# Dummy matmuls added to the TensorE stream between the router phase and the first expert

A Trainium2 kernel in raw Bass, reviewed for correctness before it was run.

## The reference

~~~python
import math
import jax
import jax.numpy as jnp
from jax import lax
import numpy as np
D_MODEL = 1024
BATCH = 1
SEQ = 512
DEPTH = 1
DEC_BATCH = 8
DEC_SEQ = 1
PAST_LEN = 2048
PAGE_SIZE = 128
N_META = 16
M_HEADS = 4
M_DK = D_MODEL // (2 * M_HEADS)
M_DV = D_MODEL // (2 * M_HEADS)
M_WIDTH = M_HEADS * M_DV
M_CHUNK = 64
A_HD = 64
A_HEADS = D_MODEL // (2 * A_HD)
A_KV_HEADS = 2
A_GROUP = A_HEADS // A_KV_HEADS
A_WIDTH = A_HEADS * A_HD
WINDOW = 128
A_BLOCK = 128
MIX_WIDTH = M_WIDTH + A_WIDTH
REL_BUCKETS = 32
REL_MAX_DIST = 128
N_EXPERTS = 32
TOP_K = 4
D_FF = D_MODEL
SWIGLU_LIMIT = 7.0
SWIGLU_ALPHA = 1.702
MOE_BLOCK = 256
DN_ALPHA = (2.0 * DEPTH) ** 0.25
DN_BETA = (8.0 * DEPTH) ** -0.25
LN_EPS = 1e-5
IN_WIDTHS = (M_HEADS * M_DK, M_HEADS * M_DK, M_WIDTH, M_WIDTH, M_HEADS, M_HEADS,
             A_WIDTH, A_KV_HEADS * A_HD, A_KV_HEADS * A_HD)
N_IN = sum(IN_WIDTHS)
F32 = jnp.float32
kernel_name = 'hymba_mlstm_swa_moe_decode_step'
def layer_norm(x, g, b):
    xf = x.astype(F32)
    mu = jnp.mean(xf, -1, keepdims=True)
    var = jnp.mean(jnp.square(xf - mu), -1, keepdims=True)
    return ((xf - mu) * lax.rsqrt(var + LN_EPS) * g.astype(F32) + b.astype(F32)).astype(x.dtype)
def rms_norm(x, g):
    xf = x.astype(F32)
    r = lax.rsqrt(jnp.mean(jnp.square(xf), -1, keepdims=True) + LN_EPS)
    return (xf * r * g.astype(F32)).astype(x.dtype)
def rel_bucket(dist):
    exact = REL_BUCKETS // 2
    d = jnp.maximum(dist, 0)
    log_b = exact + (jnp.log(jnp.maximum(d, 1).astype(F32) / exact)
                     / math.log(REL_MAX_DIST / exact) * (REL_BUCKETS - exact)).astype(jnp.int32)
    return jnp.where(d < exact, d, jnp.minimum(log_b, REL_BUCKETS - 1))
def rel_bias_heads(rel_table, dist):
    b = rel_table.astype(F32)[rel_bucket(dist)]
    return jnp.moveaxis(b, -1, 0).reshape(A_KV_HEADS, A_GROUP, *dist.shape)
def sink_softmax(s, sinks):
    sk = sinks.astype(F32).reshape(A_KV_HEADS, A_GROUP, 1)
    m = jnp.maximum(jnp.max(s, -1), sk)
    p = jnp.exp(s - m[..., None])
    return p / (jnp.sum(p, -1) + jnp.exp(sk - m))[..., None]
def split_projections(x, w_in, b_i, b_f):
    B, L, _ = x.shape
    proj = x @ w_in
    pts = [int(p) for p in np.cumsum(IN_WIDTHS)[:-1]]
    qm, km, vm, om, im, fm, qa, ka, va = jnp.split(proj, pts, axis=-1)
    heads = lambda a, h: a.reshape(B, L, h, -1)
    t = lambda a: jnp.swapaxes(a, 1, 2).astype(F32)
    q_m = t(heads(qm, M_HEADS))
    k_m = t(heads(km, M_HEADS)) * (M_DK ** -0.5)
    v_m = t(heads(vm, M_HEADS))
    ig = t(im + b_i)
    lf = jax.nn.log_sigmoid(t(fm + b_f))
    att_in = (heads(qa, A_HEADS), heads(ka, A_KV_HEADS), heads(va, A_KV_HEADS))
    return (q_m, k_m, v_m, ig, lf), om, att_in
def mlstm_chunk(carry, inp):
    C, n, m = carry
    q, k, v, ig, lf = inp
    L = q.shape[2]
    b = jnp.cumsum(lf, axis=-1)
    causal = jnp.tril(jnp.ones((L, L), bool))
    D = jnp.where(causal, b[..., :, None] - b[..., None, :] + ig[..., None, :], -jnp.inf)
    inter = b + m[..., None]
    m_t = jnp.maximum(inter, jnp.max(D, -1))
    w_inter = jnp.exp(inter - m_t)
    S = jnp.einsum('bhtd,bhsd->bhts', q, k) * jnp.exp(D - m_t[..., None])
    num = w_inter[..., None] * jnp.einsum('bhvd,bhtd->bhtv', C, q) + jnp.einsum('bhts,bhsv->bhtv', S, v)
    den = w_inter * jnp.einsum('bhd,bhtd->bht', n, q) + jnp.sum(S, -1)
    h = num / jnp.maximum(jnp.abs(den), jnp.exp(-m_t))[..., None]
    bL = b[..., -1]
    g = ig + bL[..., None] - b
    m_new = jnp.maximum(bL + m, jnp.max(g, -1))
    a = jnp.exp(bL + m - m_new)
    wg = jnp.exp(g - m_new[..., None])
    C_new = a[..., None, None] * C + jnp.einsum('bhs,bhsv,bhsd->bhvd', wg, v, k)
    n_new = a[..., None] * n + jnp.einsum('bhs,bhsd->bhd', wg, k)
    return (C_new, n_new, m_new), h
def mlstm_prompt(q, k, v, ig, lf):
    B, H, L, _ = q.shape
    init = (jnp.zeros((B, H, M_DV, M_DK), F32), jnp.zeros((B, H, M_DK), F32), jnp.zeros((B, H), F32))
    st, h_meta = mlstm_chunk(init, tuple(a[:, :, :N_META] for a in (q, k, v, ig, lf)))
    nc = (L - N_META) // M_CHUNK
    def to_chunks(a):
        a = a[:, :, N_META:]
        return jnp.moveaxis(a.reshape(B, H, nc, M_CHUNK, *a.shape[3:]), 2, 0)
    st, h_rest = lax.scan(mlstm_chunk, st, tuple(to_chunks(a) for a in (q, k, v, ig, lf)))
    h_rest = jnp.moveaxis(h_rest, 0, 2).reshape(B, H, nc * M_CHUNK, M_DV)
    return jnp.concatenate([h_meta, h_rest], axis=2), st
def swa_prompt(q, k, v, sinks, rel_table):
    B, L = q.shape[:2]
    pad = (-N_META) % A_BLOCK
    nq = (L + pad) // A_BLOCK
    qb = jnp.pad(q.astype(F32), ((0, 0), (pad, 0), (0, 0), (0, 0))).reshape(
        B, nq, A_BLOCK, A_KV_HEADS, A_GROUP, A_HD)
    def key_blocks(a):
        a = jnp.pad(a.astype(F32), ((0, 0), (pad + A_BLOCK, 0), (0, 0), (0, 0))).reshape(
            B, nq + 1, A_BLOCK, A_KV_HEADS, A_HD)
        return jnp.concatenate([a[:, :-1], a[:, 1:]], axis=2)
    kb, vb = key_blocks(k), key_blocks(v)
    r = jnp.arange(A_BLOCK)
    c = jnp.arange(2 * A_BLOCK)
    dist = r[:, None] + A_BLOCK - c[None, :]
    kpos = (jnp.arange(nq)[:, None] - 1) * A_BLOCK - pad + c[None, :]
    valid = ((dist >= 0) & (dist < WINDOW))[None] & (kpos >= 0)[:, None, :]
    s = jnp.einsum('bnqhgd,bnkhd->bnhgqk', qb, kb) * (A_HD ** -0.5) + rel_bias_heads(rel_table, dist)
    s = jnp.where(valid[None, :, None, None], s, -jnp.inf)
    p = sink_softmax(s, sinks)
    o = jnp.einsum('bnhgqk,bnkhd->bnqhgd', p, vb).reshape(B, nq * A_BLOCK, A_WIDTH)
    return o[:, pad:].astype(q.dtype)
def swa_sample(q, k, v, cache_k, cache_v, sinks, rel_table):
    B, S = q.shape[:2]
    kk = jnp.concatenate([cache_k, k.astype(cache_k.dtype)], axis=1)
    vv = jnp.concatenate([cache_v, v.astype(cache_v.dtype)], axis=1)
    qpos = PAST_LEN + jnp.arange(S)
    kpos = jnp.concatenate([PAST_LEN - WINDOW + jnp.arange(WINDOW), PAST_LEN + jnp.arange(S)])
    dist = qpos[:, None] - kpos[None, :]
    valid = (dist >= 0) & (dist < WINDOW)
    qg = q.reshape(B, S, A_KV_HEADS, A_GROUP, A_HD).astype(F32)
    s = jnp.einsum('bqhgd,bkhd->bhgqk', qg, kk.astype(F32)) * (A_HD ** -0.5) + rel_bias_heads(rel_table, dist)
    s = jnp.where(valid, s, -jnp.inf)
    p = sink_softmax(s, sinks)
    o = jnp.einsum('bhgqk,bkhd->bqhgd', p, vv.astype(F32)).reshape(B, S, A_WIDTH)
    return o.astype(q.dtype), kk[:, -WINDOW:], vv[:, -WINDOW:]
def merge_groups(h_m, o_m, att, g_m, g_a, w_out):
    B, H, L, _ = h_m.shape
    hm = jnp.swapaxes(h_m, 1, 2).reshape(B, L, M_WIDTH).astype(o_m.dtype) * jax.nn.sigmoid(o_m)
    y = jnp.concatenate([rms_norm(hm, g_m), rms_norm(att, g_a)], axis=-1)
    return y @ w_out
def moe_ffn(x, w_router, b_router, w1, b1, w2, b2):
    xf = x.reshape(-1, D_MODEL)
    T = xf.shape[0]
    logits = (xf @ w_router + b_router).astype(F32)
    top_v, top_i = lax.top_k(logits, TOP_K)
    gates = jax.nn.softmax(top_v, axis=-1)
    A = T * TOP_K
    blk = max(8, min(MOE_BLOCK, A // N_EXPERTS))
    nb = -(-A // blk) + N_EXPERTS
    e_flat = top_i.reshape(-1)
    tok_flat = jnp.repeat(jnp.arange(T, dtype=jnp.int32), TOP_K)
    g_flat = gates.reshape(-1)
    order = jnp.argsort(e_flat, stable=True)
    e_s, tok_s, g_s = e_flat[order], tok_flat[order], g_flat[order]
    counts = jnp.bincount(e_flat, length=N_EXPERTS)
    starts = jnp.cumsum(counts) - counts
    padded = (counts + blk - 1) // blk * blk
    pends = jnp.cumsum(padded)
    dest = (pends - padded)[e_s] + jnp.arange(A) - starts[e_s]
    rows = nb * blk
    row_tok = jnp.full((rows,), T, jnp.int32).at[dest].set(tok_s)
    row_gate = jnp.zeros((rows,), F32).at[dest].set(g_s)
    blk_exp = jnp.minimum(jnp.searchsorted(pends, jnp.arange(nb) * blk, side='right'), N_EXPERTS - 1)
    def run_block(args):
        toks, gate, e = args
        xb = xf[jnp.minimum(toks, T - 1)]
        h = xb @ w1[e] + b1[e]
        x_glu = jnp.minimum(h[:, 0::2], SWIGLU_LIMIT)
        x_lin = jnp.clip(h[:, 1::2], -SWIGLU_LIMIT, SWIGLU_LIMIT)
        a = x_glu * jax.nn.sigmoid(SWIGLU_ALPHA * x_glu) * (x_lin + 1.0)
        y = a @ w2[e] + b2[e]
        return y.astype(F32) * gate[:, None]
    ys = lax.map(run_block, (row_tok.reshape(nb, blk), row_gate.reshape(nb, blk), blk_exp))
    out = jax.ops.segment_sum(ys.reshape(rows, D_MODEL), row_tok, num_segments=T + 1)[:T]
    return out.reshape(x.shape).astype(x.dtype)
def setup_inputs(seed: int = 0) -> dict:
    key = jax.random.key(seed)
    ks = jax.random.split(key, 26)
    nrm = lambda k, shape, scale: jax.random.normal(k, shape, F32) * scale
    return {
        'x_prompt': nrm(ks[0], (BATCH, SEQ, D_MODEL), 1.0),
        'x_sample': nrm(ks[1], (DEC_BATCH, DEC_SEQ, D_MODEL), 1.0),
        'cache_swa_k': nrm(ks[2], (DEPTH, DEC_BATCH, WINDOW, A_KV_HEADS, A_HD), 1.0),
        'cache_swa_v': nrm(ks[3], (DEPTH, DEC_BATCH, WINDOW, A_KV_HEADS, A_HD), 1.0),
        'state_mlstm_C': nrm(ks[4], (DEPTH, DEC_BATCH, M_HEADS, M_DV, M_DK), 0.5),
        'state_mlstm_n': nrm(ks[5], (DEPTH, DEC_BATCH, M_HEADS, M_DK), 0.5),
        'state_mlstm_m': nrm(ks[6], (DEPTH, DEC_BATCH, M_HEADS), 1.0),
        'meta_tokens': nrm(ks[7], (N_META, D_MODEL), 1.0),
        'rel_bias': nrm(ks[8], (REL_BUCKETS, A_HEADS), 0.5),
        'w_in': nrm(ks[9], (DEPTH, D_MODEL, N_IN), D_MODEL ** -0.5),
        'b_igate': nrm(ks[10], (DEPTH, M_HEADS), 0.1),
        'b_fgate': 3.0 + 3.0 * jax.random.uniform(ks[11], (DEPTH, M_HEADS), F32),
        'attn_sinks': nrm(ks[12], (DEPTH, A_HEADS), 0.5),
        'g_mlstm_out': 1.0 + nrm(ks[13], (DEPTH, M_WIDTH), 0.02),
        'g_attn_out': 1.0 + nrm(ks[14], (DEPTH, A_WIDTH), 0.02),
        'w_out': nrm(ks[15], (DEPTH, MIX_WIDTH, D_MODEL), DN_BETA * MIX_WIDTH ** -0.5),
        'ln1_g': 1.0 + nrm(ks[16], (DEPTH, D_MODEL), 0.02),
        'ln1_b': nrm(ks[17], (DEPTH, D_MODEL), 0.02),
        'w_router': nrm(ks[18], (DEPTH, D_MODEL, N_EXPERTS), D_MODEL ** -0.5),
        'b_router': nrm(ks[19], (DEPTH, N_EXPERTS), 0.01),
        'w_moe1': nrm(ks[20], (DEPTH, N_EXPERTS, D_MODEL, 2 * D_FF), D_MODEL ** -0.5),
        'b_moe1': nrm(ks[21], (DEPTH, N_EXPERTS, 2 * D_FF), 0.01),
        'w_moe2': nrm(ks[22], (DEPTH, N_EXPERTS, D_FF, D_MODEL), DN_BETA * D_FF ** -0.5),
        'b_moe2': nrm(ks[23], (DEPTH, N_EXPERTS, D_MODEL), 0.01),
        'ln2_g': 1.0 + nrm(ks[24], (DEPTH, D_MODEL), 0.02),
        'ln2_b': nrm(ks[25], (DEPTH, D_MODEL), 0.02),
    }
def reference(x_prompt, x_sample, cache_swa_k, cache_swa_v, state_mlstm_C, state_mlstm_n, state_mlstm_m,
              meta_tokens, rel_bias, w_in, b_igate, b_fgate, attn_sinks, g_mlstm_out, g_attn_out, w_out,
              ln1_g, ln1_b, w_router, b_router, w_moe1, b_moe1, w_moe2, b_moe2, ln2_g, ln2_b):
    B = x_prompt.shape[0]
    meta = jnp.broadcast_to(meta_tokens.astype(x_prompt.dtype)[None], (B, N_META, D_MODEL))
    xp = jnp.concatenate([meta, x_prompt], axis=1)
    xs = x_sample
    kp_l, vp_l, Cp_l, np_l, mp_l = [], [], [], [], []
    ks_l, vs_l, Cs_l, ns_l, ms_l = [], [], [], [], []
    for l in range(DEPTH):
        (qm, km, vm, ig, lf), om, (qa, ka, va) = split_projections(xp, w_in[l], b_igate[l], b_fgate[l])
        h, (C, n, m) = mlstm_prompt(qm, km, vm, ig, lf)
        att = swa_prompt(qa, ka, va, attn_sinks[l], rel_bias)
        mix = merge_groups(h, om, att, g_mlstm_out[l], g_attn_out[l], w_out[l])
        xp = layer_norm(DN_ALPHA * xp + mix, ln1_g[l], ln1_b[l])
        ff = moe_ffn(xp, w_router[l], b_router[l], w_moe1[l], b_moe1[l], w_moe2[l], b_moe2[l])
        xp = layer_norm(DN_ALPHA * xp + ff, ln2_g[l], ln2_b[l])
        kp_l.append(ka[:, -WINDOW:].astype(cache_swa_k.dtype))
        vp_l.append(va[:, -WINDOW:].astype(cache_swa_v.dtype))
        Cp_l.append(C.astype(state_mlstm_C.dtype))
        np_l.append(n.astype(state_mlstm_n.dtype))
        mp_l.append(m.astype(state_mlstm_m.dtype))
        (qm, km, vm, ig, lf), om, (qa, ka, va) = split_projections(xs, w_in[l], b_igate[l], b_fgate[l])
        st = (state_mlstm_C[l].astype(F32), state_mlstm_n[l].astype(F32), state_mlstm_m[l].astype(F32))
        (C, n, m), h = mlstm_chunk(st, (qm, km, vm, ig, lf))
        att, kbuf, vbuf = swa_sample(qa, ka, va, cache_swa_k[l], cache_swa_v[l], attn_sinks[l], rel_bias)
        mix = merge_groups(h, om, att, g_mlstm_out[l], g_attn_out[l], w_out[l])
        xs = layer_norm(DN_ALPHA * xs + mix, ln1_g[l], ln1_b[l])
        ff = moe_ffn(xs, w_router[l], b_router[l], w_moe1[l], b_moe1[l], w_moe2[l], b_moe2[l])
        xs = layer_norm(DN_ALPHA * xs + ff, ln2_g[l], ln2_b[l])
        ks_l.append(kbuf)
        vs_l.append(vbuf)
        Cs_l.append(C.astype(state_mlstm_C.dtype))
        ns_l.append(n.astype(state_mlstm_n.dtype))
        ms_l.append(m.astype(state_mlstm_m.dtype))
    y_prompt = xp[:, N_META:]
    y_sample = xs
    return (y_prompt, y_sample,
            jnp.stack(kp_l), jnp.stack(vp_l), jnp.stack(Cp_l), jnp.stack(np_l), jnp.stack(mp_l),
            jnp.stack(ks_l), jnp.stack(vs_l), jnp.stack(Cs_l), jnp.stack(ns_l), jnp.stack(ms_l))
_drawn_inputs = setup_inputs
def setup_inputs(seed=0):
    import zlib
    import numpy as np
    out = dict(_drawn_inputs(seed))
    spreads = {}
    factors = {'attn_sinks': 8.0,
     'g_mlstm_out': 11.581,
     'g_attn_out': 10.585,
     'b_router': 2.782,
     'b_moe1': 8.0,
     'b_moe2': 8.0,
     'ln2_g': 8.082,
     'ln2_b': 7.957}
    for name, (base, spread) in spreads.items():
        noise = np.random.default_rng([zlib.crc32(name.encode()), seed]).standard_normal(out[name].shape)
        drawn = base * np.exp(spread * noise) if base else spread * noise
        out[name] = jnp.asarray(drawn.astype(out[name].dtype))
    for name, factor in factors.items():
        out[name] = (out[name] * factor).astype(out[name].dtype)
    return out
~~~

## The kernel before

This version passed the check below.

Parts that the change does not touch are left out, as marked.

~~~python
from contextlib import ExitStack
import numpy as np
import concourse.bass as bass
from concourse import mybir
ALU = mybir.AluOpType
ACT = mybir.ActivationFunctionType
F32 = mybir.dt.float32
I32 = mybir.dt.int32
U32 = mybir.dt.uint32
AX = mybir.AxisListType.X
P = 128
D = 1024
KT = D // P
SEQ, NS, NM = 512, 8, 16
NT = SEQ // P
META = 32
SM = META + NM
COLS = SEQ + SM
H, DV = 4, 128
HA, G, HD = 8, 4, 64
NB, B8 = 8, 8
E, TOPK = 32, 4
GROUPS = (3, 3, 2, 4, 2, 3, 2, 2)
ROUND = len(GROUPS)
FIRST = tuple(sum(GROUPS[:a]) for a in range(ROUND))
PER = sum(GROUPS)
FIRST_PAIR = tuple(sum((n + 1) // 2 for n in GROUPS[:a]) for a in range(ROUND))
PAIRS = sum((n + 1) // 2 for n in GROUPS)
ROUNDS = E // ROUND
XBUF = ((0, 1, 2), (3, 4, 5), (0, 1), (2, 3, 4, 5), (0, 1), (2, 3, 4), (0, 1), (4, 5))
XUSE = tuple(sum(i in b for b in XBUF) for i in range(6))
WIDE = GROUPS.index(4)
YUSE = (8, 8, 4, 1)
AHEAD = E
BANK0 = tuple(b[0] for b in XBUF)
FIXED = 2
TURN = 6
EARLY = [1] * ROUND
OVER = 22
NTOK = SEQ + NS
ALPHA = 2.0 ** 0.25
EPS = 1e-5
TILES = (NT, 0, 1, 2, 3)
LIMIT, SWI = 7.0, 1.702
NEG = -1e30
BIG = 4096.0
FIRST_LIST = 32 * GROUPS[0]
LIST_SIZES = tuple(max(GROUPS[i::4]) for i in range(4))
GAP = 4.0 * NTOK
SETTLED = (0, 1, 2, NT, 3)
LISTG = 20
MAGIC = 12582912.0
CH = 256
RELW = 384
RING = 12
STREAM = 6
W1 = [4, 5, 3, 0, 1, 2, 6, 7]
W2 = [[8, 9, 10, 11], [12, 13, 14, 15]]
SLOTS = 16
HALF = COLS // 2
HALFQ = (SEQ + NS) // 2
CHUNKS = [("kv", 2568), ("v", 1024), ("v", 1280), ("k", 512), ("k", 768), ("q", 0), ("q", 256),
# ... lines 63 to 100 left out
PLAN, EARLY_UNITS = projection_plan()
BANKS_A = 6
UNIT_BANK = [u % BANKS_A if u < EARLY_UNITS else 6 + (u - EARLY_UNITS) % 2 for u in range(len(PLAN))]
# ... lines 104 to 110 left out
BAND_LOAD = len(CHUNKS)
W_OUT = BAND_LOAD + 1
N_STREAM = W_OUT + 4
BEFORE = [sum(stream_incs(t) for t in range(s, N_STREAM, STREAM)) if s < STREAM else 0 for s in range(SLOTS)]
# ... lines 115 to 132 left out
PRIME = 2
# ... lines 134 to 136 left out
class Chain:
    def __init__(self, eng, sem):
        self.eng, self.sem, self.count, self.base, self.start, self.per_round = eng, sem, {}, {}, {}, {}
    def __call__(self, ins, sem=None, wait=True):
        s = self.sem if sem is None else sem
        self.count[s.name] = self.count.get(s.name, 0) + 1
# ... lines 143 to 157 left out
def decoder_layer(nc, x_prompt, x_sample, cache_k, cache_v, st_C, st_n, st_m, meta, rel_bias, w_in, b_ig, b_fg,
# ... lines 159 to 161 left out
    x1_dram = nc.dram_tensor("x1_rows", (NTOK, D), F32).ap()
    y_dram = nc.dram_tensor("expert_rows", (NTOK, D), F32).ap()
    table = nc.dram_tensor("token_lists", (E, 32, LISTG, 4), F32).ap()
    row_dram = nc.dram_tensor("sample_rows", (NS, 2, 512), F32).ap()
    band_dram = nc.dram_tensor("relative_bias_band", (HA, P, 2 * P), F32).ap()
# ... lines 167 to 172 left out
    with ctx:
        def sb(name, n, dt=F32):
            return ctx.enter_context(nc.sbuf_tensor(name, [P, n], dt))
        def sem(name):
            return ctx.enter_context(nc.semaphore(name))
        ring = ctx.enter_context(nc.sbuf_tensor("ring", [P, RING, 2048], F32))
        X = ctx.enter_context(nc.sbuf_tensor("X", [P, NT + 1, D], F32))
        mix = ctx.enter_context(nc.sbuf_tensor("mix", [P, NT + 1, D], F32))
        xT_t = sb("xT", KT * COLS)
        qmT = ctx.enter_context(nc.sbuf_tensor("qmT", [P, H, COLS], F32))
        kmT = ctx.enter_context(nc.sbuf_tensor("kmT", [P, H, COLS], F32))
        kn = ctx.enter_context(nc.sbuf_tensor("kn", [P, NT + 1, 512], F32))
        vaug = ctx.enter_context(nc.sbuf_tensor("vaug", [P, NT + 1, H * (DV + 1)], F32))
        kva = ctx.enter_context(nc.sbuf_tensor("kva", [P, NT + 1, CH], F32))
        kaT = sb("kaT", COLS)
        cst = ctx.enter_context(nc.sbuf_tensor("cst", [P, 4, P], F32))
        ident, strict, causal, ones = (cst[:, i, :] for i in range(4))
        GC = ctx.enter_context(nc.sbuf_tensor("GC", [P, NT + 1, 68], F32))
        sm_t = sb("smalls", 1420)
# ... lines 192 to 215 left out
        KQ = [ring[:, 0, 1024 * i:1024 * i + 1024].rearrange("p (w n) -> p w n", w=2) for i in range(2)]
        ST = ring[0:68, 10, 1024:1024 + COLS]
# ... lines 218 to 220 left out
        WV, CT, NUM = (ring[:, 11, 516 * i:516 * (i + 1)].rearrange("p (h c) -> p h c", h=H) for i in range(3))
# ... lines 222 to 247 left out
        LG = vf[:, 0:160].rearrange("p (t e) -> p t e", e=E)
        SEL = vf[:, 160:320].rearrange("p (t e) -> p t e", e=E)
        SUM = vf[:, 320:480].rearrange("p (t e) -> p t e", e=E)
        GT_ = vf[:, 480:640].rearrange("p (t e) -> p t e", e=E)
# ... lines 252 to 254 left out
        OH = [vf[:, 832 + 128 * i:960 + 128 * i].rearrange("p (k e) -> p k e", e=E) for i in range(2)]
        OR, OG = (vf[:, 1088 + 128 * i:1216 + 128 * i].rearrange("p (k e) -> p k e", e=E) for i in range(2))
# ... lines 257 to 263 left out
        GTT = kaT[:, 0:P]
        GTS = kaT[0:E, P:2 * P]
# ... lines 266 to 295 left out
        NUMS = sml(32).rearrange("p (b h) -> p b h", h=H)
# ... lines 297 to 327 left out
        tabi = ctx.enter_context(nc.sbuf_tensor("tabi", [1, 2 * (AHEAD + OVER) + 1], I32))
        tab = tabi[:, 0:2 * (AHEAD + OVER)].rearrange("p (c j) -> p c j", c=2)
        n_extra = tabi[0:1, 2 * (AHEAD + OVER):2 * (AHEAD + OVER) + 1]
        PS = ctx.enter_context(nc.psum_tensor("PS", [P, 8, 512], F32))
# ... lines 332 to 377 left out
        def _(sp):
            sp.dma_start(cst[:, 0:4, :], consts[:, 0:4 * P].rearrange("p (i n) -> p i n", i=4)).then_inc(cst_in, 16)
            for tt in range(2):
                sp.dma_start(X[:, tt, :], xp[:, tt, :]).then_inc(x_in[tt], 16)
# ... lines 382 to 574 left out
        def _(pool):
# ... lines 576 to 634 left out
            link(nc.gpsimd.memset(powc, -0.5), wait=False)
            nc.gpsimd.iota(iota, [[1, E]], base=0, channel_multiplier=0, allow_small_or_imprecise_dtypes=True)
            nc.gpsimd.iota(slots_at, [[1, FIRST_LIST]], base=-int(BIG), channel_multiplier=0, allow_small_or_imprecise_dtypes=True)
            nc.gpsimd.iota(tokid, [[P, NT + 1]], base=0, channel_multiplier=1,
                           allow_small_or_imprecise_dtypes=True).then_inc(iota_done, 1)
            def rms_power(tt):
                r = NS if small(tt) else P
# ... lines 642 to 1001 left out
        def _(pe):
# ... lines 1003 to 1007 left out
            def unit(kind, a, b):
# ... lines 1009 to 1013 left out
                if kind == "x":
# ... lines 1015 to 1017 left out
                    for k in range(4):
                        ins = tr(dst[:, P * k:P * k + r], X[0:r, a, P * (4 * b + k):P * (4 * b + k) + P], ident[0:r, 0:r])
                elif kind in ("o", "kv", "v"):
                    pair = 1 if kind == "kv" else 2
# ... lines 1022 to 1051 left out
                elif kind == "gc":
                    pe.wait_ge(gate_rows, 1)
                    for tt in range(NT + 1):
                        ins = tr(dst[0:rows_of(tt), 68 * tt:68 * tt + 68], ST[:, cols_of(tt)], ident[0:68, 0:68])
                elif kind == "ms":
                    for h in range(H):
                        ins = mm(dst[:, SM * h:SM * h + SM], ident[0:H, h:h + 1].to_broadcast([H, P]), ra[:, SEQ:COLS],
                                 start=True, stop=True)
                elif kind == "mb":
                    ins = mm(dst, ident[0:H, a:a + 1].to_broadcast([H, P]), ra[:, 0:SEQ], start=True, stop=True)
                elif kind == "kn":
                    if a == 0:
# ... lines 1064 to 1067 left out
                    for t in range(NT):
                        ins = tr(dst[:, P * t:P * t + P], kmT[:, a, P * t:P * t + P], ident)
                elif kind == "kns":
                    for h in range(H):
                        ins = tr(dst[0:SM, P * h:P * h + P], kmT[:, h, SEQ:COLS], ident)
                elif kind == "kaT":
                    if a == 0:
                        emptied_unit("kv", 0, NT)
                    for t in range(NT) if a == 0 else [NT]:
                        o = P * t if a == 0 else 0
                        ins = tr(dst[:, o:o + rows_of(t)], kva[0:rows_of(t), t, 0:P], ident[0:rows_of(t), 0:rows_of(t)])
                elif kind == "qs":
                    for h in range(H):
                        ins = tr(dst[0:NS, P * h:P * h + P], qmT[:, h, SEQ:SEQ + NS], ident)
                elif kind == "vT":
                    emptied_unit("v", 1, NT)
                    for h in range(H):
                        ins = tr(dst[:, NS * h:NS * h + NS], vaug[0:NS, NT, (DV + 1) * h:(DV + 1) * h + DV], ident[0:NS, 0:NS])
                elif kind == "st":
                    for n in range(NT):
                        ins = mm(dst[:, P * n:P * n + P], kmT[:, a, P * n:P * n + P], qmT[:, a, P * n:P * n + P],
                                 start=True, stop=True)
                elif kind == "am":
                    pe.wait_ge(s_sel, 1)
                    ins = mm(dst[:, 0:NS * H], ones[0:NS, :], Asel.rearrange("p b h -> p (b h)"), start=True, stop=True)
                elif kind == "sk":
                    if a == 0:
                        pe.wait_ge(ch_in, 16)
                        pe.wait_ge(cnew_in, 16 * 2 * NS)
                    for b4 in range(4):
                        ins = tr(dst[:, P * b4:P * b4 + P], cK[:, 4 * a + b4, :], ident)
                elif kind == "ss":
                    if a == 0:
                        emptied_unit("sk", 1, 0)
                        emptied_unit("a", A0 + 3, 1)
                    for b8 in range(NS):
                        ins = mm(dst[:, G * b8:G * b8 + G], KTs[HD * a:HD * a + HD, b8, :],
                                 qaS[HD * a:HD * a + HD, :, b8], start=True, stop=True)
                elif kind == "sc":
                    emptied_unit("ss", 0, 0)
                    emptied_unit("ss", 1, 0)
                    ins = tr(dst[0:64, 0:P], STs, ident)
                elif kind == "sp":
                    pe.wait_ge(s_pn, 1)
                    ins = tr(dst[:, 0:64], SEx, ident[0:64, 0:64])
                elif kind == "so":
                    emptied_unit("sp", 0, 0)
                    pe.wait_ge(cv_in, 16)
                    for kv in range(2):
                        for b8 in range(NS):
                            o = 32 * kv + G * b8
                            ins = mm(dst[0:HD, o:o + G], cV[:, b8, HD * kv:HD * kv + HD], PTs[:, o:o + G], start=True, stop=True)
                elif kind == "nt":
                    pe.wait_ge(s_num, NS)
                    for h in range(H):
                        ins = tr(dst[0:NS, DV * h:DV * h + DV], NUMS[:, :, h], ident)
                elif kind == "sot":
                    emptied_unit("so", 0, 0)
                    for h in range(HA):
                        o = 32 * (h // G) + h % G
                        ins = tr(dst[0:NS, HD * h:HD * h + HD], OTs[:, o:o + 29:G], ident[0:HD, 0:HD])
                ins.then_inc(unit_mm, 1)
            def units_until(first, *key):
# ... lines 1131 to 1136 left out
            pe.wait_ge(rel_in, 32)
            mm(bank(7)[0:HA, 0:RELW], relt, rel_c[:, 0:RELW], start=True, stop=True).then_inc(rel_mm, 1)
            u = units_until(u, "st", H - 1, 0)
            pe.wait_ge(rel_done, 1)
# ... lines 1141 to 1143 left out
            def new_state(n, k_rows, wv):
                pe.wait_ge(wv_ready, n)
                for h in range(H):
                    ins = mm(heads(4)[:, h, :], k_rows[:, DV * h:DV * h + DV], wv[:, h, :], start=True, stop=True)
                ins.then_inc(state_mm, 1)
            def prompt_chunk(n):
# ... lines 1150 to 1152 left out
                for h in range(H):
                    mm(heads(0)[:, h, :], qmT[:, h, P * n:P * n + P], CT[:, h, :], start=True, stop=True)
                for h in range(H):
                    ins = mm(heads(2)[:, h, :], Pm[:, h, n, :], vaug[:, n, :].rearrange("p (h c) -> p h c", h=H)[:, h, :],
                             start=True, stop=True)
                ins.then_inc(out_mm, 1)
                new_state(n + 2, kn[:, n, :], WV)
# ... lines 1160 to 1173 left out
            def scores(i):
# ... lines 1175 to 1178 left out
                for c in range(2 * half, 2 * half + 2):
                    for to, w, at in parts:
                        for kv in range(2):
                            pr = slice(HD * kv, HD * kv + HD)
                            o = 256 * (c % 2) + to
                            ins = mm(bank(2 * half + kv)[:, o:o + w], qaT[pr, c, P * n:P * n + P], kaT[pr, at:at + w],
                                     start=True, stop=True)
                ins.then_inc(at_mm, 1)
            def turn_weights(i):
# ... lines 1188 to 1192 left out
                    emptied_unit("sot", 0, 0)
                    emptied_unit("nt", 0, 0)
                else:
                    pe.wait_ge(at_out, i - 1)
                for t, h in enumerate(half_heads(half)):
                    for kb in range(2):
                        m = 2 * t + kb
                        w = SM if n == 0 and kb == 0 else P
                        ins = tr(bank(4 + 2 * half + m // 4)[0:w, P * (m % 4):P * (m % 4) + P], Ssb[:, h, P * kb:P * kb + w], ident)
                ins.then_inc(at_tr, 1)
            def weighted_values(i):
                n, half = i // 2, i % 2
                pe.wait_ge(at_pt, i + 1)
                k0 = SM if n == 0 else P
                for t, h in enumerate(half_heads(half)):
                    v = slice(P + HD * (h // G), P + HD * (h // G) + HD)
                    prev = kva[0:k0, NT if n == 0 else n - 1, v]
                    dst = bank(4 + 2 * half)[:, HD * t:HD * t + HD]
                    mm(dst, PTa[0:k0, 8 * half + 2 * t, :], prev, start=True, stop=False)
                    ins = mm(dst, PTa[:, 8 * half + 2 * t + 1, :], kva[:, n, v], start=False, stop=True)
                ins.then_inc(at_pv, 1)
            scores(0)
            scores(1)
            pe.wait_ge(state_ready, NT + 1)
            for h in range(H):
                tr(bank(4)[:, DV * h:DV * h + DV], CT[:, h, 0:DV], ident)
            tr(bank(5)[0:H, 0:P], CT[:, :, DV], ident).then_inc(fin_mm, 1)
            def turn_rows(i):
                tt = TILES[i]
                r = NS if small(tt) else P
                pe.wait_ge(rms_scaled, i + 1)
                if i:
                    pe.wait_ge(mt_cp, i)
                else:
                    pe.wait_ge(at_max, 2 * NT - 1)
                for k in range(KT):
                    ins = tr(bank(k // 4)[:, P * (k % 4):P * (k % 4) + r], mix[0:r, tt, P * k:P * k + P], ident[0:r, 0:r])
                ins.then_inc(mt_mm, 1)
            def project(i, half, part=range(KT)):
                s0 = W_OUT
                if half == 0:
                    pe.wait_ge(mt_cp, i + 1)
                    if i == 0:
                        pe.wait_ge(at_max, 2 * NT)
                    if i >= 2:
                        pe.wait_ge(ln_stat, i - 1)
                if small(TILES[i]):
                    for k in range(KT):
                        if k % 2 == 0:
                            pe.wait_ge(slot_in[(s0 + k // 2) % STREAM], streamed(s0 + k // 2))
                        for t in range(4):
                            ins = mm(bank(2)[32 * t:32 * t + NS, 0:256], mixT[i % 2][:, k, 0:NS],
                                     rowpair((s0 + k // 2) % STREAM)[:, k % 2, 256 * t:256 * t + 256],
                                     start=(k == 0), stop=(k == KT - 1))
                else:
                    for k in part:
                        ins = mm(bank(2 + 2 * (i % 2) + half), mixT[i % 2][:, k, :],
                                 rowpair((s0 + k // 2) % STREAM)[:, k % 2, 512 * half:512 * half + 512],
                                 start=(k == 0), stop=(k == KT - 1))
                if KT - 1 in part:
                    ins.then_inc(op_mm, 1)
            def turn_x1(i):
                tt = TILES[i]
                r = NS if small(tt) else P
                pe.wait_ge(x1_done, i + 1)
                if 0 < i < NT:
                    pe.wait_ge(lg_done, i)
                    pe.wait_ge(place_ready, i)
                for k in range(KT):
                    ins = tr(bank((6 if i < NT else 0) + k // 4)[:, P * (k % 4):P * (k % 4) + r], X[0:r, tt, P * k:P * k + P], ident[0:r, 0:r])
                ins.then_inc(x1_mm, 1)
            def logits(i):
                r = NS if small(TILES[i]) else P
                pe.wait_ge(x1_cp, i + 1)
                if i == 0:
                    pe.wait_ge(router_in, 32)
                if i == NT:
                    pe.wait_ge(lg_done, NT)
                for k in range(KT):
                    ins = mm(bank(6)[0:r, 0:E], x1T[:, k, 0:r], wr[:, k, :], start=(k == 0), stop=(k == KT - 1))
                ins.then_inc(lg_mm, 1)
            def rank_tokens(i):
                r = NS if small(TILES[i]) else P
                pe.wait_ge(sel_ready, i + 1)
                pe.wait_ge(x1_cp, i + 1)
                if i:
                    pe.wait_ge(place_ready, i)
                    mm(bank(7)[0:r, 0:E], ones[:, 0:r], SUM[:, i - 1, :], start=True, stop=False)
                mm(bank(7)[0:r, 0:E], strict[:, 0:r], SEL[:, i, :], start=(i == 0), stop=True).then_inc(rank_mm, 1)
            def first_list(i):
                tt = TILES[i]
                r = NS if small(tt) else P
                pe.wait_ge(hot_ready, i + 1)
                for g in range(GROUPS[0]):
                    for c in range(4):
                        ins = mm(bank(5)[32 * c:32 * c + 32, 2 * g:2 * g + 2], first_hot[0:r, i, 32 * g:32 * g + 32],
                                 token_of[0:r, tt, :], start=(i == 0 and g == 0), stop=(i == NT and g == GROUPS[0] - 1))
                if i == NT:
                    ins.then_inc(list_mm, 1)
            def turn_small_gates():
                pe.wait_ge(gt_ready, 1)
                mm(bank(7)[0:E, 64:64 + NS], GT_[0:NS, NT, :], ident[0:NS, 0:NS], start=True, stop=True).then_inc(gt_mm, 1)
            def turn_gates(n):
                pe.wait_ge(gt_ready, 3 + n)
                for tt in ((0, 1), (2,), (3,))[n]:
                    ins = mm(bank(4)[E * tt:E * tt + E, 0:P], GT_[:, tt, :], ident, start=True, stop=True)
                ins.then_inc(gt_mm, 1)
            def second_biases(tt, b, half):
                rows = slice(0, E) if small(tt) else slice(E * tt, E * tt + E)
                return mm(bank(b), GTS if small(tt) else GTT[rows, :], b2sb[rows, 512 * half:512 * half + 512], start=True, stop=True)
            turn_weights(0)
            scores(2)
            for i in range(2 * NT):
                if i == 2 * NT - 1:
                    turn_rows(0)
                weighted_values(i)
                if i + 1 < 2 * NT:
                    turn_weights(i + 1)
                if i + 3 < 2 * NT:
                    scores(i + 3)
            project(0, 0)
            turn_rows(1)
            for i in range(1, NT + 1):
                project(i, 0)
                if i >= 2:
                    rank_tokens(i - 2)
                if i == 3:
                    turn_small_gates()
                if i < NT:
                    turn_rows(i + 1)
                project(i, 1, range(KT // 2))
                turn_x1(i - 1)
                project(i, 1, range(KT // 2, KT))
                logits(i - 1)
            pe.wait_ge(ln_stat, NT + 1)
            turn_gates(0)
            for i in range(NT - 1):
                first_list(i)
            pe.wait_ge(gt_cp, 2)
            pe.wait_ge(b2_in, 64)
            second_biases(0, 2, 0)
            second_biases(1, 3, 0).then_inc(b2_mm, 1)
            turn_x1(NT)
            rank_tokens(NT - 1)
            logits(NT)
            turn_gates(1)
            second_biases(0, 0, 1)
            second_biases(1, 1, 1).then_inc(b2_mm, 1)
            first_list(NT - 1)
            rank_tokens(NT)
            pe.wait_ge(lg_done, NT + 1)
            mm(bank(6)[0:E, 0:E], ones[:, 0:E], SUM[:, NT, :], start=True, stop=True)
            mm(bank(6)[0:E, E:E + 1], SUM[:, NT, :], ones[:, 0:1], start=True, stop=True).then_inc(count_mm, 1)
            pe.wait_ge(gt_cp, 3)
            second_biases(2, 2, 0)
            second_biases(2, 3, 1).then_inc(b2_mm, 1)
            first_list(NT)
            pe.wait_ge(y_ready, 2)
            second_biases(NT, 0, 0)
            second_biases(NT, 1, 1).then_inc(b2_mm, 1)
            turn_gates(2)
            def turn_tokens(count, a, landed):
                pe.wait_ge(idx_ready, count + 1)
                for g in range(GROUPS[a]):
                    i = XBUF[a][g]
                    pe.wait_ge(xg_in[i], landed[g])
                    for u in range(2):
                        o = 256 * (g % 2) + P * u
                        ins = tr(bank(6 + g // 2)[:, o:o + P], xg[i][:, P * u:P * u + P], ident)
                    if g % 2 == 1 or g == GROUPS[a] - 1:
                        ins.then_inc(xt_mm, 1)
            def first_product(a, k, s, arrived):
                pe.wait_ge(slot_in[s], arrived)
                for g in range(GROUPS[a]):
                    first_part(a, k, s, g)
            def first_part(a, k, s, g):
                for t in range(4):
                    ins = mm(bank(BANK0[a] + g)[32 * t:32 * t + 32, :],
                             xgT[XBUF[a][g]][:, P * (k % 2) + 32 * (k // 2):P * (k % 2) + 32 * (k // 2) + 32],
                             slot(s)[:, 512 * t:512 * t + 512], start=(k == 0), stop=(k == KT - 1))
                if k == KT - 1:
                    ins.then_inc(l1_mm, 1)
                elif g == GROUPS[a] - 1:
                    ins.then_inc(chunk_used, 1)
            def turn_activations(group, g):
                pe.wait_ge(a_ready, group + (g + 1))
                if g >= 2:
                    pe.wait_ge(turn_ready, group + (g - 1))
                for u in range(2):
                    ins = tr(bank(6 + g % 2)[:, P * u:P * u + P], lt[g % 2][:, u::2], ident)
                ins.then_inc(turn_mm, 1)
            def second_product(a, group, g, slots, arrived):
                pe.wait_ge(turn_ready, group + (g + 1))
                for f in range(KT):
                    if g == 0 and f % 2 == 0:
                        pe.wait_ge(slot_in[slots[f // 2]], arrived[f // 2])
                    for t in range(4):
                        ins = mm(bank(BANK0[a] + g)[32 * t:32 * t + 32, 0:256],
                                 aT[g % 2][:, P * (f % 2) + 32 * (f // 2):P * (f % 2) + 32 * (f // 2) + 32],
                                 rowpair(slots[f // 2])[:, f % 2, 256 * t:256 * t + 256], start=(f == 0), stop=(f == KT - 1))
                    if g == GROUPS[a] - 1 and f % 2 == 1 and f < KT - 1:
                        ins.then_inc(chunk_used, 1)
                ins.then_inc(l2_mm, 1)
            def expert(j, a):
                n, group, nxt = j * ROUND + a, first_group(j, a), (a + 1) % ROUND
                last = isinstance(n, int) and n == E - 1
                def ahead(k):
                    if not last and k < EARLY[nxt]:
                        first_product(nxt, k, W1[k], landed_w1(n + 1, k))
                for k in range(EARLY[a], KT):
                    first_product(a, k, W1[k], landed_w1(n, k))
                    if k == TURN and not last:
                        turn_tokens(n + 1, nxt, [gathered(j, a + 1, g) for g in range(GROUPS[nxt])])
                if not last:
                    pe.wait_ge(xt_ready, first_pair(j, a + 2))
                    pe.wait_ge(y_done, group + 2)
                ahead(0)
                turn_activations(group, 0)
                ahead(1)
                turn_activations(group, 1)
                for g in range(GROUPS[a]):
                    second_product(a, group, g, W2[a % 2], [landed_w2(j, a, c) for c in range(4)])
                    if g + 2 < GROUPS[a]:
                        ahead(g + 2)
                        turn_activations(group, g + 2)
            pe.wait_ge(place_ready, NT + 1)
            turn_tokens(0, 0, [16] * GROUPS[0])
            pe.wait_ge(gt_cp, 4)
            second_biases(3, 3, 0)
            second_biases(3, 4, 1).then_inc(b2_mm, 1)
            pe.wait_ge(xt_ready, 2)
            pe.wait_ge(y_ready, 4)
            first_product(0, 0, W1[0], landed_w1(0, 0))
            pe.wait_ge(order_hot, 1)
            mm(bank(5)[0:1, 0:E], tokid[0:E, 0:1], hot, start=True, stop=True).then_inc(order_mm, 1)
            mm(bank(5)[0:1, E:2 * E], rankc, ident[0:E, 0:E], start=True, stop=True).then_inc(order_mm, 1)
            for k in range(1, 5):
                first_product(0, k, W1[k], landed_w1(0, k))
            for k in range(5, KT):
                pe.wait_ge(slot_in[W1[k]], landed_w1(0, k))
            for g in range(GROUPS[0]):
                for k in range(5, KT):
                    first_part(0, k, W1[k], g)
                if g == 1:
                    turn_activations(0, 0)
            turn_activations(0, 1)
            arrived = [landed_w2(0, 0, c) for c in range(4)]
            second_product(0, 0, 0, W2[0], arrived)
            turn_activations(0, 2)
            second_product(0, 0, 1, W2[0], arrived)
            pe.wait_ge(turn_ready, 3)
            turn_tokens(1, 1, [gathered(0, 1, g) for g in range(GROUPS[1])])
            second_product(0, 0, 2, W2[0], arrived)
            pe.wait_ge(xt_ready, first_pair(0, 2))
            pe.wait_ge(y_ready, NT + 1)
            first_product(1, 0, W1[0], landed_w1(1, 0))
            for a in range(1, ROUND):
                expert(0, a)
            with pe.Fori(1, ROUNDS - 1) as j:
                for a in range(ROUND):
                    expert(j, a)
            for a in range(ROUND):
                expert(ROUNDS - 1, a)
            n_over = pe.value_load(n_extra, min_val=0, max_val=OVER)
            with pe.Fori(0, OVER) as q:
                with pe.If(q < n_over):
                    group = q * 4 + PER * ROUNDS
                    turn_tokens(q + AHEAD, WIDE, [q * 16 + 16 * (ROUNDS * XUSE[i] + 1) for i in XBUF[WIDE]])
                    pe.wait_ge(xt_ready, q * 2 + (PAIRS * ROUNDS + 2))
                    pe.wait_ge(y_done, group + 2)
                    extra = [q * 16 + (BEFORE[W1[k]] + 16 * (E + 1)) for k in range(KT)]
                    for k in range(KT):
                        first_product(WIDE, k, W1[k], extra[k])
                    turn_activations(group, 0)
                    for g in range(4):
                        if g < 3:
                            turn_activations(group, g + 1)
                        second_product(WIDE, group, g, W2[0], [q * 16 + (BEFORE[W2[0][c]] + 16 * (E // 2 + 1)) for c in range(4)])
            pe.wait_ge(idx_ready, n_over + AHEAD)
            pe.wait_ge(xt_ready, n_over * 2 + PAIRS * ROUNDS)
            pe.wait_ge(y_done, n_over * 4 + (PER * ROUNDS + 2))
            pe.wait_ge(z_in, 16 * (2 * NS + 1))
            pe.wait_ge(z_sum, 1)
            mm(bank(7)[:, 0:1], row_mean, zsum[:, NT:NT + 1], start=True, stop=True).then_inc(z_mm, 1)
            pe.wait_ge(z_sq, 1)
            mm(bank(7)[:, 1:2], row_mean, zsq[:, NT:NT + 1], start=True, stop=True).then_inc(z_mm, 1)
        @block.vector
        def _(dve):
            V = nc.vector
            link = Chain(dve, dve_chain)
            V.memset(X[0:64, NT, :], 0.0).then_inc(zeroed, 1)
            V.memset(blank[:, :, 2:4], 0.0).then_inc(zeroed, 1)
            V.memset(blank[:, :, 0:2], 4.0 * NTOK).then_inc(zeroed, 1)
            for c in range(4):
                V.memset(cadd[32 * c:32 * c + 32, 0:1], float(c))
            V.memset(cadd[:, 1:2], 0.0)
            for c in range(4):
                V.memset(caddg[32 * c:32 * c + 32, 0:1], GAP + c)
            V.memset(caddg[:, 1:2], GAP)
            V.memset(wgp, 0.0)
            link(V.memset(ST, 0.0))
            vh = vaug[:, :, :].rearrange("p t (h c) -> p t h c", h=H)
            link(V.memset(vh[:, :, :, DV:DV + 1], 1.0))
            pmeta, pprompt = slice(SEQ + META, COLS), slice(0, SEQ)
            smp = slice(SEQ, SEQ + NS)
            def empty(kind, a, b):
                u = unit_index(kind, a, b)
                dve.wait_ge(unit_mm, u + 1)
                src = bank(UNIT_BANK[u])
                if kind == "x":
                    r = rows_of(a)
                    ins = V.tensor_copy(xT[:, 4 * b:4 * b + 4, cols_of(a)],
                                        src.rearrange("p (k n) -> p k n", n=P)[:, :, 0:r])
                elif kind == "kv":
                    if small(b):
                        link(V.tensor_copy(kva[0:SM, b, 0:P], src[0:SM, 0:P]))
                        ins = V.tensor_copy(kva[0:SM, b, P:CH], src[64:64 + SM, 0:P])
                    else:
                        ins = V.tensor_copy(kva[:, b, :], src[:, 0:CH])
                elif kind == "v":
                    r = rows_of(b)
                    if small(b):
                        for t in range(2):
                            ins = V.tensor_copy(vh[0:r, b, 2 * t:2 * t + 2, 0:DV],
                                                src[64 * t:64 * t + r, 0:CH].rearrange("p (h c) -> p h c", h=2))
                            if t == 0:
                                link(ins)
                    else:
                        ins = V.tensor_copy(vh[:, b, :, 0:DV], src.rearrange("p (h c) -> p h c", h=H))
                elif kind == "g":
                    cs = slice(HALF * b, HALF * b + HALF)
                    link(V.tensor_scalar(ra[:, cs], src[0:4, 0:HALF], big_b[0:4, :], None, ALU.add))
                    ins = V.tensor_scalar(rb[:, cs], src[32:36, 0:HALF], bf_b[32:36, :], None, ALU.add)
                elif kind == "k":
                    ins = V.tensor_scalar(kmT[:, a - K0, HALF:COLS], src[:, 0:HALF], float(DV) ** -0.5, None, ALU.mult)
                elif kind == "q":
                    ins = V.tensor_copy(qmT[:, a - Q0, HALFQ:2 * HALFQ], src[:, 0:HALFQ])
                elif kind == "a":
                    link(V.tensor_copy(qaT[:, a - A0, HALFQ:SEQ], src[:, 0:SEQ - HALFQ]))
                    ins = V.tensor_copy(qaS[:, a - A0, :], src[:, SEQ - HALFQ:SEQ - HALFQ + NS])
                elif kind == "gc":
# ... lines 1534 to 1623 left out
            dve.wait_ge(s_exp, 1)
            link(V.tensor_tensor(Asel, ident[0:NS, 0:NS].unsqueeze(2).to_broadcast([NS, NS, H]),
                                 sa.unsqueeze(1).to_broadcast([NS, NS, H]), ALU.mult), s_sel)
            kns_ = h8(kn[0:NS, NT, :])
# ... lines 1628 to 2070 left out
_INS = ["x_prompt", "x_sample", "cache_swa_k", "cache_swa_v", "state_mlstm_C", "state_mlstm_n", "state_mlstm_m",
        "meta_tokens", "rel_bias", "w_in", "b_igate", "b_fgate", "attn_sinks", "g_mlstm_out", "g_attn_out", "w_out",
        "ln1_g", "ln1_b", "w_router", "b_router", "w_moe1", "b_moe1", "w_moe2", "b_moe2", "ln2_g", "ln2_b"]
_OUTS = [(1, SEQ, D), (NS, 1, D), (1, 1, P, 2, HD), (1, 1, P, 2, HD), (1, 1, H, DV, DV), (1, 1, H, DV), (1, 1, H),
         (1, NS, P, 2, HD), (1, NS, P, 2, HD), (1, NS, H, DV, DV), (1, NS, H, DV), (1, NS, H)]
def kernel(**inputs):
# ... lines 2077 to 2083 left out
    for name, a in named:
        arrays[f"in_{name}_dram"] = a
        args.append(nc.dram_tensor(f"in_{name}_dram", a.shape, _mybir.dt.from_np(a.dtype), kind="ExternalInput").ap())
    for i, shape in enumerate(_OUTS):
        args.append(nc.dram_tensor(f"out_{i}_dram", shape, F32, kind="ExternalOutput").ap())
# ... lines 2089 to 2092 left out
~~~

## The change

The change fills the stretches where TensorE waits on other engines between the last output projection and the first expert product. A helper, `keep_busy(n)`, issues n matmuls of `ident` against the `strict` and `causal` constants into the upper half of bank 7, and nothing reads their results. Five calls of 4, 2, 8, 3 and 2 matmuls keep the array active through the idle gaps, so that its clock gate stays open and the expert products start at full rate. No semaphore or result of the existing program changes.

~~~diff
--- before.py
+++ after.py
@@ -1299,8 +1299,11 @@
                 ins.then_inc(gt_mm, 1)
             def second_biases(tt, b, half):
                 rows = slice(0, E) if small(tt) else slice(E * tt, E * tt + E)
                 return mm(bank(b), GTS if small(tt) else GTT[rows, :], b2sb[rows, 512 * half:512 * half + 512], start=True, stop=True)
+            def keep_busy(n):
+                for _ in range(n):
+                    mm(bank(7)[:, 256:512], ident, cst[:, 1:3, :].rearrange("p i n -> p (i n)"), start=True, stop=True)
             turn_weights(0)
             scores(2)
             for i in range(2 * NT):
                 if i == 2 * NT - 1:
@@ -1331,8 +1334,9 @@
             pe.wait_ge(gt_cp, 2)
             pe.wait_ge(b2_in, 64)
             second_biases(0, 2, 0)
             second_biases(1, 3, 0).then_inc(b2_mm, 1)
+            keep_busy(4)
             turn_x1(NT)
             rank_tokens(NT - 1)
             logits(NT)
             turn_gates(1)
@@ -1345,13 +1349,16 @@
             mm(bank(6)[0:E, E:E + 1], SUM[:, NT, :], ones[:, 0:1], start=True, stop=True).then_inc(count_mm, 1)
             pe.wait_ge(gt_cp, 3)
             second_biases(2, 2, 0)
             second_biases(2, 3, 1).then_inc(b2_mm, 1)
+            keep_busy(2)
             first_list(NT)
             pe.wait_ge(y_ready, 2)
             second_biases(NT, 0, 0)
             second_biases(NT, 1, 1).then_inc(b2_mm, 1)
+            keep_busy(8)
             turn_gates(2)
+            keep_busy(3)
             def turn_tokens(count, a, landed):
                 pe.wait_ge(idx_ready, count + 1)
                 for g in range(GROUPS[a]):
                     i = XBUF[a][g]
@@ -1419,8 +1426,9 @@
             turn_tokens(0, 0, [16] * GROUPS[0])
             pe.wait_ge(gt_cp, 4)
             second_biases(3, 3, 0)
             second_biases(3, 4, 1).then_inc(b2_mm, 1)
+            keep_busy(2)
             pe.wait_ge(xt_ready, 2)
             pe.wait_ge(y_ready, 4)
             first_product(0, 0, W1[0], landed_w1(0, 0))
             pe.wait_ge(order_hot, 1)
~~~

## The check

The check is the build for the chip, then a run in the instruction-level simulator with its race detector on. The run must end, and the outputs must be finite and agree with the reference within bounds. The ways it can end:

A. it passes
B. a data race: two accesses to the same memory (SBUF, PSUM or DRAM) that nothing orders, a PSUM bank conflict among them
C. a semaphore race: a wait that different increments can meet, or an increment or clear that is not ordered with a wait and can change what the wait sees
D. deadlock or hang: instructions wait on each other for ever, whether the build finds the cycle, the simulator stops, or the run times out
E. NaN or inf turns up in an output or on the way
F. wrong values: finite, but they differ from the reference by more than the check allows
G. a read of memory that was never written or still holds another tile's data, or an access out of bounds
H. the build refuses the kernel: no space, an operand or instruction that the hardware rules do not allow, or a check of the builder such as low-precision accumulation
I. the chip stops the program with an error

## The review, before the run

**Operands and shape.** `cst[:, 1:3, :]` merges to 256 contiguous columns, and the output `bank(7)[:, 256:512]` is 256 fp32 in one bank. `ident` and `cst` come from one early DMA, and earlier TensorE work already uses them. A later write into the `causal` slice that nothing orders after these matmuls would be a race, and no shown line makes one.

**Semaphores.** The new matmuls wait on nothing and increment nothing, so every count stays as it was. A deadlock or a semaphore race has no opening.

**Accumulation bits.** `start=True` over 128 partitions clears the written-bits of all of bank 7. In this phase the only multi-matmul group there is in `rank_tokens`, whose two matmuls are adjacent. The open `first_list` group is in bank 5. Completed data in bank 7 is not erased.

**Bytes.** Columns 256:512 miss the ranks (0:32), the small gates (64:72) and the third token block of `turn_tokens(0, 0, ...)` (0:256). No useful value is overwritten.

**Bank 7 against its readers, call by call.** The PSUM page of the Trainium skill says two engines on the same bank and 32-partition quadrant collide even at disjoint columns. Disjoint columns therefore do not settle the question. `keep_busy` writes all four quadrants.

1. `keep_busy(4)`: `logits(3)` waited `x1_cp` 4, so the `turn_x1(3)` contents are copied out. `turn_x1(3)` waited `place_ready` 3, so ranks 0 to 2 are consumed. `gt_cp` 2 covers the small gates. Safe.

2. `keep_busy(2)` before `first_list(NT)`: `rank_tokens(NT)` has just written `bank(7)[0:8, 0:32]` and raised `rank_mm` to 5. The placement of the last tile then reads it. The PE waits up to this call are `lg_done` NT+1 and `gt_cp` 3. Neither names that read: one concerns the logits in bank 6, the other the gate copy out of bank 4. A wait that needs the last ranks, `hot_ready` NT+1, is inside `first_list(NT)`, one line later. Only a hidden order (rank read before the third gate copy) could order this pair.

3. `keep_busy(8)` and `keep_busy(3)`: both follow `hot_ready` 5, which needs the last ranks. Probably safe.

4. `keep_busy(2)` after `second_biases(3, 4, 1)`: `turn_tokens(0, 0, ...)` has three groups. Group 2 goes to `bank(6 + g // 2)`, which is bank 7, columns 0:256. The copy into `xgT` reads it after the second `xt_mm`. The wait that proves the copy finished, `pe.wait_ge(xt_ready, 2)`, stands directly after the dummy matmuls. `gt_cp` 4 belongs to `turn_gates(2)`, issued before the tokens were turned, so nothing shown orders the copy before the write.

**What speaks for a pass.** The author chose columns that avoid every live byte, so a checker that compares byte ranges finds nothing. The two matmuls with separate `order_mm` increments in bank 5 hint that same-bank traffic at other columns may already occur and pass. The two bias matmuls before each doubtful call also give readers time to finish, so a check by actual overlap in time could stay quiet. On the other side, the existing code signals `xt_mm` once per bank and alternates banks in `turn_activations`, the layout of a kernel written to bank-level ordering.

**Least trusted place.** The last `keep_busy(2)` ahead of `pe.wait_ge(xt_ready, 2)`, then the `keep_busy(2)` ahead of `first_list(NT)`. Both write bank 7 while a read of that bank may be in flight. Moving each call behind the wait that follows it would close the gap.

**Numerics and uninitialised reads.** The outputs are discarded and the inputs are finite constants. No concern.

Chances: A 0.40, B 0.52, C 0.01, D 0.01, E 0.01, F 0.02, G 0.01, H 0.01, I 0.01.

Forecast: B

## The result

The version failed with a data race.

~~~text
PsumBankConflict: PSUM bank conflict (core 0): DVE READ(PS) and the earlier PE WRITE(PS) both use PSUM bank 7, partitions 0-31, and nothing orders them: the earlier instruction is PE instruction #1026 and engine DVE is only synchronized with PE instructions through #1020. Two engines may not access one 2048-byte PSUM bank within the same 32-partition quadrant at the same time, reads included and whether or not their bytes overlap (here partitions 0-127 on PE and 0-127 on DVE): the bank is one single-ported RAM per partition and the hardware does not arbitrate. On trn2 the NEFF runs to completion and NRT reports TRAINIUM_NC_ERROR_TYPE_PSUM_COLLISION (NRT_EXEC_COMPLETED_WITH_ERR, code 1004), a colliding read can return corrupted data and a colliding Activation or DVE write is mostly dropped; measured for every pairing of a PE write, an Activation read or write and a DVE read or write in one block, clean across quadrants and across banks. Order the two with a semaphore wait, or put them on different banks. (neuron-cc's scheduler fences such pairs, in a pass concourse does not run; Tile serializes the accesses to each PSUM bank.)
Prior Instruction I-6814 :  PE Matmult out=[dt.float32@PS_set+3840:[[4096, 128], [1, 256]]] in=[dt.float32@cst_set+128:[[512, 128], [1, 256]], dt.float32@cst_set:[[512, 128], [1, 128]]] start_tensor_calc=True stop_tensor_calc=True tile_size=(128, 128) tile_position=(0, 0) 
Current Instruction I-13302 : DVE TensorScalarPtr wait:S[rank_mm]>=5 out=[dt.float32@smalls_set+1098:[[1420, 128], [1, 1]]] in=[dt.float32@vaug_set+288:[[2580, 128], [1, 1]], -4096, dt.float32@PS_set+3584:[[4096, 128], [1, 1]]] op0=AluOpType.mult reverse0=False op1=AluOpType.add reverse1=False apply_transpose=False is_tensor_scalar_addr=False is_scalar_tensor_tensor=True is_tensor_tensor_scan=False negate_second_output=False  update:S[dve_chain]++1
~~~

## The repair

A later version passed the same check. Against the failing version:

~~~diff
--- before.py
+++ after.py
@@ -1294,21 +1294,21 @@
                 mm(bank(7)[0:E, 64:64 + NS], GT_[0:NS, NT, :], ident[0:NS, 0:NS], start=True, stop=True).then_inc(gt_mm, 1)
             def turn_gates(n):
                 pe.wait_ge(gt_ready, 3 + n)
                 for tt in ((0, 1), (2,), (3,))[n]:
                     ins = mm(bank(4)[E * tt:E * tt + E, 0:P], GT_[:, tt, :], ident, start=True, stop=True)
                 ins.then_inc(gt_mm, 1)
             def second_biases(tt, b, half):
                 rows = slice(0, E) if small(tt) else slice(E * tt, E * tt + E)
                 return mm(bank(b), GTS if small(tt) else GTT[rows, :], b2sb[rows, 512 * half:512 * half + 512], start=True, stop=True)
-            def keep_busy(n):
+            def keep_busy(n, b):
                 for _ in range(n):
-                    mm(bank(7)[:, 256:512], ident, cst[:, 1:3, :].rearrange("p i n -> p (i n)"), start=True, stop=True)
+                    mm(bank(b)[:, 256:512], ident, cst[:, 1:3, :].rearrange("p i n -> p (i n)"), start=True, stop=True)
             turn_weights(0)
             scores(2)
             for i in range(2 * NT):
                 if i == 2 * NT - 1:
                     turn_rows(0)
                 weighted_values(i)
                 if i + 1 < 2 * NT:
                     turn_weights(i + 1)
                 if i + 3 < 2 * NT:
@@ -1329,41 +1329,42 @@
                 logits(i - 1)
             pe.wait_ge(ln_stat, NT + 1)
             turn_gates(0)
             for i in range(NT - 1):
                 first_list(i)
             pe.wait_ge(gt_cp, 2)
             pe.wait_ge(b2_in, 64)
             second_biases(0, 2, 0)
             second_biases(1, 3, 0).then_inc(b2_mm, 1)
-            keep_busy(4)
+            keep_busy(4, 0)
             turn_x1(NT)
             rank_tokens(NT - 1)
             logits(NT)
             turn_gates(1)
             second_biases(0, 0, 1)
             second_biases(1, 1, 1).then_inc(b2_mm, 1)
             first_list(NT - 1)
             rank_tokens(NT)
             pe.wait_ge(lg_done, NT + 1)
             mm(bank(6)[0:E, 0:E], ones[:, 0:E], SUM[:, NT, :], start=True, stop=True)
             mm(bank(6)[0:E, E:E + 1], SUM[:, NT, :], ones[:, 0:1], start=True, stop=True).then_inc(count_mm, 1)
             pe.wait_ge(gt_cp, 3)
             second_biases(2, 2, 0)
             second_biases(2, 3, 1).then_inc(b2_mm, 1)
-            keep_busy(2)
+            keep_busy(2, 4)
             first_list(NT)
             pe.wait_ge(y_ready, 2)
             second_biases(NT, 0, 0)
             second_biases(NT, 1, 1).then_inc(b2_mm, 1)
-            keep_busy(8)
+            keep_busy(8, 4)
             turn_gates(2)
-            keep_busy(3)
+            pe.wait_ge(idx_ready, 1)
+            keep_busy(3, 5)
             def turn_tokens(count, a, landed):
                 pe.wait_ge(idx_ready, count + 1)
                 for g in range(GROUPS[a]):
                     i = XBUF[a][g]
                     pe.wait_ge(xg_in[i], landed[g])
                     for u in range(2):
                         o = 256 * (g % 2) + P * u
                         ins = tr(bank(6 + g // 2)[:, o:o + P], xg[i][:, P * u:P * u + P], ident)
                     if g % 2 == 1 or g == GROUPS[a] - 1:
@@ -1421,19 +1422,19 @@
                     second_product(a, group, g, W2[a % 2], [landed_w2(j, a, c) for c in range(4)])
                     if g + 2 < GROUPS[a]:
                         ahead(g + 2)
                         turn_activations(group, g + 2)
             pe.wait_ge(place_ready, NT + 1)
             turn_tokens(0, 0, [16] * GROUPS[0])
             pe.wait_ge(gt_cp, 4)
             second_biases(3, 3, 0)
             second_biases(3, 4, 1).then_inc(b2_mm, 1)
-            keep_busy(2)
+            keep_busy(2, 5)
             pe.wait_ge(xt_ready, 2)
             pe.wait_ge(y_ready, 4)
             first_product(0, 0, W1[0], landed_w1(0, 0))
             pe.wait_ge(order_hot, 1)
             mm(bank(5)[0:1, 0:E], tokid[0:E, 0:1], hot, start=True, stop=True).then_inc(order_mm, 1)
             mm(bank(5)[0:1, E:2 * E], rankc, ident[0:E, 0:E], start=True, stop=True).then_inc(order_mm, 1)
             for k in range(1, 5):
                 first_product(0, k, W1[k], landed_w1(0, k))
             for k in range(5, KT):
~~~

## Why

The fault is `keep_busy(2)` ahead of `first_list(NT)`, together with the helper's fixed target `bank(7)[:, 256:512]`.

`rank_tokens` raises `rank_mm` once per call. It is called for 0, 1 and 2 inside the projection loop, then for `NT - 1`, then for `NT`, so `rank_mm` reaches 5 at `rank_tokens(NT)`. That call covers `TILES[4]`, which is tile 3, so it writes all 128 partitions of bank 7, columns 0 to 31. The DVE instruction in the report waits `S[rank_mm]>=5` and reads `PS_set+3584`. Since 3584 is 7 × 512, that is bank 7, column 0.

On PE, six matmuls follow the last matmul of `rank_tokens(NT)`: two count sums into bank 6, `second_biases(2, 2, 0)`, `second_biases(2, 3, 1)`, and the two dummies. If that last matmul is #1020 and waits are not numbered, the dummies are #1025 and #1026. This fits "only synchronized with PE instructions through #1020". The prior instruction writes `PS_set+3840`, which is 3584 + 256, and reads `cst_set+128`, so it is certainly a dummy matmul.

PE passes `lg_done` NT+1 and `gt_cp` 3 on the way. The report shows that neither orders the DVE rank read against the dummies. PE therefore wrote bank 7 while that read was still to come. The columns differ, but the rule is per bank and quadrant.

The repair gives the helper a bank argument. `keep_busy(2, 4)` removes the reported pair: `pe.wait_ge(gt_cp, 3)` stands just above it, and by its name it marks `turn_gates(1)`'s bank 4 as copied out. The dummies and the rank read are then in different banks, so that pair is separated rather than ordered, and the wait orders the dummies after bank 4's copy.

The other edits apply the same care:
- `keep_busy(8, 4)` uses bank 4 before `turn_gates(2)` refills it.
- After `turn_gates(2)`, bank 4 waits for its copy, so the next call uses bank 5. That bank holds the `first_list` results, so `pe.wait_ge(idx_ready, 1)` is added first. `turn_tokens(0, 0, ...)` already waited for the same value, so the wait only moves earlier.
- `keep_busy(2, 5)` leaves bank 7 while the third token block may still be being copied from it.
- `keep_busy(4, 0)` moves a call that shown waits already covered in bank 7. Bank 0 is also free there, because `project(NT, 0)` waited `mt_cp` 5.

The repair also keeps the second and third calls out of bank 5. A dummy with `start=True` there would clear the written-bits of the `first_list` group while it is open, or write its bank before its result is read.

The evidence does not settle whether the later calls into bank 7 would have failed too, since the run stopped at the first conflict. The numbering of #1020 is an inference from the count. No run shows whether the dummies improve speed.

## On a chip

It can do harm on a chip: the Trainium skill's PSUM page says a TensorE write and a VectorE read that meet in one bank and quadrant raise `PSUM_COLLISION`, end with status 1004 and can return wrong data, even at disjoint columns. Here the read is of token ranks, so a corrupted value could misplace tokens. Nothing shown says how often the two would truly overlap in time.

## The review in hindsight

The letter was right, and item 2 named the exact pair: ranks raised to `rank_mm` 5, a dummy write in bank 7, and no shown wait between them. The deciding step was to set byte ranges aside and reason per bank and quadrant.

It ranked the last `keep_busy(2)` first and this one second; the failing run never got as far as settling the other.

One error and two unproven judgements remain. It said `rank_tokens(NT)` writes `bank(7)[0:8, 0:32]`, but `TILES = (NT, 0, 1, 2, 3)` makes call 4 the full tile 3, and the report shows 128 partitions.

It called `keep_busy(8)` and `keep_busy(3)` probably safe on `hot_ready` 5. The existing guard for reusing the rank columns is `place_ready`, as in `rank_tokens` and in `pe.wait_ge(place_ready, NT + 1)`, and both calls stand before that last wait.

Its repair proposal, moving each call behind the next wait, would place this call behind `hot_ready` 5, which has the same weakness; not run.

The 0.40 for a pass rested mainly on a checker that compares bytes or actual overlap in time, though ending B as stated covers accesses that nothing orders and names a PSUM bank conflict among them. The possible hidden order was a fair doubt, since the rank reads and the gate copies are not shown.

## What to carry to other kernels

Filler instructions whose results nobody reads still own their destination bank while they run. For each one, list every access by another engine, read or write, to that PSUM bank in the quadrants the filler writes, and find the wait that puts the access wholly before or wholly after the filler; choosing unused columns is no substitute. If the filler starts an accumulation, also check that no other group is open in that bank, because on trn2 the start clears the written-bits of the whole bank in each quadrant it writes.
